# A change to a kernel

A Trainium2 kernel in raw Bass. Each change is traced through the code before it is run; then its result is given, and at the end why.

## The inputs

From the reference program:

~~~python
D_MODEL = 1024
BATCH = 1
SEQ = 512
DEPTH = 2
DEC_BATCH = 8
DEC_SEQ = 1
PAST_LEN = 512
PAGE_SIZE = 128
M_HEADS = 4
M_HEAD_DIM = 128
G_HEADS = 4
G_KEY_DIM = 64
G_VAL_DIM = 128
G_GATE_RANK = 16
G_GATE_TAU = 16.0
A_HEADS = 8
A_QK_DIM = 64
A_V_DIM = 128
CHUNK = 64
Q_BLOCK = 128
FFN_HIDDEN = 2816
CONV_WIDTH = 3
NORM_EPS = 1e-6
N_REC_LAYERS = (DEPTH + 1) // 2
N_ATT_LAYERS = DEPTH // 2
M_W = M_HEADS * M_HEAD_DIM
GK_W = G_HEADS * G_KEY_DIM
GV_W = G_HEADS * G_VAL_DIM
REC_IN_SIZES = (M_W, M_W, M_W, M_W, M_HEADS, M_HEADS, GK_W, GK_W, GV_W, GV_W, G_GATE_RANK)
REC_IN_W = sum(REC_IN_SIZES)
REC_OUT_W = M_W + GV_W
A_QK_W = A_HEADS * 2 * A_QK_DIM
A_V_W = A_HEADS * A_V_DIM
ATT_IN_W = 2 * A_QK_W + A_V_W
kernel_name = 'hybrid_mlstm_gla_diffattn_convffn_step'
~~~

The reference program's inputs, by name, type and shape:

~~~text
x_prompt: float32 [1, 512, 1024]
x_sample: float32 [8, 1, 1024]
state_mlstm_C: float32 [1, 8, 4, 128, 128]
state_mlstm_n: float32 [1, 8, 4, 128]
state_mlstm_m: float32 [1, 8, 4]
state_gla_S: float32 [1, 8, 4, 64, 128]
state_ffn_conv: float32 [2, 8, 2, 2816]
cache_k: float32 [1, 40, 128, 8, 128]
cache_v: float32 [1, 40, 128, 8, 128]
page_table: int32 [8, 4]
norm_mix_g: float32 [2, 1024]
norm_ffn_g: float32 [2, 1024]
rec_w_in: float32 [1, 1024, 3608]
rec_b_mgate: float32 [1, 8]
rec_w_gate_up: float32 [1, 16, 256]
rec_b_gate: float32 [1, 256]
rec_m_norm_g: float32 [1, 128]
rec_g_norm_g: float32 [1, 128]
rec_w_out: float32 [1, 1024, 1024]
att_w_in: float32 [1, 1024, 3072]
att_q_norm_g: float32 [1, 64]
att_k_norm_g: float32 [1, 64]
att_lambda_q1: float32 [1, 64]
att_lambda_k1: float32 [1, 64]
att_lambda_q2: float32 [1, 64]
att_lambda_k2: float32 [1, 64]
att_out_norm_g: float32 [1, 128]
att_w_out: float32 [1, 1024, 1024]
ffn_w_up: float32 [2, 1024, 2816]
ffn_w_gate: float32 [2, 1024, 2816]
ffn_conv_w: float32 [2, 3, 2816]
ffn_conv_b: float32 [2, 2816]
ffn_w_down: float32 [2, 2816, 1024]
~~~

## The kernel

This version passes the check below. Parts that the changes do not touch are left out, as marked.

~~~python
import math
from contextlib import ExitStack
import concourse.bass as bass
import numpy as np
from concourse import mybir
P = 128
D_MODEL, T, B = 1024, 512, 8
NT = T + B
HALF = NT // 2
KT = D_MODEL // P
M_HEADS, G_PAIRS, A_HEADS, A_QK = 4, 2, 8, 64
G_KEY = 64
FFN = 2816
# ... lines 14 to 19 left out
LC_G = 64
NC_G = T // LC_G
SUB = 16
# ... lines 23 to 31 left out
FIRST_SLABS = [28, 0, 4, 8, 12]
# ... lines 33 to 51 left out
    at, out = 0, {}
# ... lines 53 to 56 left out
class Steps:
    def __init__(self, sem, names):
        self.sem, self.names = sem, names.split()
        self.n = len(self.names)
    def at(self, name, r=0):
        return r * self.n + self.names.index(name) + 1
    def all(self, r):
        return r * self.n
def build(nc, a):
    F32, F32R, I32 = mybir.dt.float32, mybir.dt.float32r, mybir.dt.int32
    ALU, ACT, AX = mybir.AluOpType, mybir.ActivationFunctionType, mybir.AxisListType
    V, S, G, TE = nc.vector, nc.scalar, nc.gpsimd, nc.tensor
    ds = bass.ds
    ctx = ExitStack()
    with ctx:
# ... lines 72 to 79 left out
        def sem(name):
            return ctx.enter_context(nc.semaphore(name))
# ... lines 82 to 97 left out
        at = [norm_at]
# ... lines 99 to 101 left out
        at = [region]
# ... lines 103 to 114 left out
        at = [work]
# ... lines 116 to 122 left out
        at = [work]
# ... lines 124 to 130 left out
        kv = place("kv", [P, B, P], at=at)
# ... lines 132 to 142 left out
        at = [region]
        lx = place("lx", [P, 8, SUB, SUB], at=at)
        dg = place("dg", [P, 4, 512], at=at)
        ke = place("ke", [P, NC_G, 3, 48], at=at)
        g_vt = place("g_vt", [64, 2, NC_G, P], at=at)
        g_s = place("g_s", [P, P], at=at)
        assert at[0] <= region + 16 * NT * 4, at[0] - region - 16 * NT * 4
        at = [work]
        log_a = place("log_a", [P, G_PAIRS, NT], at=at)
        bc = place("bc", [P, T], at=at)
        sub0 = place("sub0", [P, NC_G, 4], at=at)
        a_end = place("a_end", [P, NC_G], at=at)
        a_s = place("a_s", [P, B], at=at)
        g_qs = place("g_qs", [P, T], at=at)
        g_qd = place("g_qd", [P, T], at=at)
        g_kd = place("g_kd", [P, T], at=at)
        g_att = place("g_att", [64, 2, NC_G, LC_G], at=at)
        g_kdt = place("g_kdt", [64, NC_G, P], at=at)
# ... lines 161 to 163 left out
        at = [region]
# ... lines 165 to 167 left out
        at = [region]
# ... lines 169 to 175 left out
        at = [region]
# ... lines 177 to 184 left out
        qs = place("qs", [P, A_HEADS, B], at=at)
        ks = place("ks", [P, A_HEADS, B], at=at)
# ... lines 187 to 210 left out
        qd = place("qd", [P, A_HEADS, P], at=at)
        at = [region]
# ... lines 213 to 217 left out
        ps = ctx.enter_context(nc.psum_tensor("ps", [P, 8, 512], F32))
# ... lines 219 to 221 left out
        def c_(name):
            for table, t in ((CONSTS, cst), (CONSTS_REC, crec), (CONSTS_ATT, catt)):
                cols = columns(table)[0]
                if name in cols:
                    return t[:, cols[name][0]:cols[name][1]]
        def half(bank, h):
            return ps[:, bank + h, 0:HALF]
        def pair(bank):
            return ps[:, bank:bank + 2, 0:HALF]
        def two(ap):
            return ap.rearrange("p (a t) -> p a t", a=2)
        IDENT, ONES = c_("ident"), c_("ones")
# ... lines 234 to 242 left out
        c_out, cs_out, gs_out, gss_out = sem("c_out"), sem("cs_out"), sem("gs_out"), sem("gss_out")
        conv_out = sem("conv_out")
        dg_out, diag_in = sem("dg_out"), sem("diag_in")
# ... lines 246 to 249 left out
        nA = Steps(sem("norm_act"), "sq0 sq1 sq2 sq3 sq4 sq5 sq6 sq7 lr rms hi0 hi1 hi2 hi3 hi4 hi5 hi6 hi7")
        nD = Steps(sem("norm_dve"), "n0 lo0 n1 lo1 n2 lo2 n3 lo3 n4 lo4 n5 lo5 n6 lo6 n7 lo7")
        nP = Steps(sem("norm_pe"), "s0 s1 s2 s3 s4 s5 s6 s7")
        gtD = Steps(sem("gate_dve"), "f i neg lf b m lfm ms ri a nm r20 r21 r22 r23 s0 s1 s2 mo0")
        gtA = Steps(sem("gate_act"), "exp ln acol")
        gtP = Steps(sem("gate_pe"), "acol")
        mP = Steps(sem("mlstm_pe"), "bc0 bc1 bc2 bcs scores vtr ktr num0 st0 num1 st1 num2 st2 num3 st3 kb qb dens ssq")
        mA = Steps(sem("mlstm_act"), "ws wi en e kt vt gate abs abs_s sq lr rms")
        mD = Steps(sem("mlstm_dve"), "em qw ve p cn0 cn1 cn2 cn3 nend den rden h vw kw nw ns nq kv cs cq hs dn rd hs2 t mix")
        hA, hD = Steps(sem("mlstm_out_act"), "hi"), Steps(sem("mlstm_out_dve"), "lo")
        mG = Steps(sem("mlstm_pool"), "dk cw dq")
        lP = Steps(sem("decay_pe"), "up")
        lA = Steps(sem("decay_act"), "exp ln")
# ... lines 263 to 272 stand in the diff
        NEXT = "sqq lrq rq kr sqk vr lrk rk vt ssq ssk vtr qn kn"
        def both(engine, names):
            last = " ".join(n for n in names.split() if n not in NEXT.split())
            return Steps(sem("att_" + engine), names), Steps(sem("last_" + engine), last)
        aP, zP = both("pe", "s0 qb s1 ssq t0 v0 s2 t1 v1 s3 t2 v2 t3 v3 st ssk sso mb vtr pv")
        aA, zA = both("act", "sqq ex0 qb ex1 lrq rq att0 ex2 att1 kr sqk ex3 att2 att3 sqo vr lrk rk lro ro se vt")
        aD, zD = both("dve", "m0 x0 nx0 r0 rc0 e0 a0 m1 x1 nx1 mul0 red0 r1 rc1 e1 a1 m2 x2 nx2 mul1 red1 r2 rc2 e2 a2 "
                      "m3 x3 nx3 mul2 red2 r3 rc3 e3 a3 mul3 red3 smax dmx qn kn msv sub mix oall lall")
        aG = Steps(sem("att_pool"), "qd ks vs")
        bP = Steps(sem("first_pe"), "sqs ssq ssk vtr")
        bA = Steps(sem("first_act"), "sqs lrs rqs sqq lrq rq kr sqk vr lrk rk vt")
        bD = Steps(sem("first_dve"), "qs qn kn")
        lamP = Steps(sem("lam_pe"), "sum")
        lamA = Steps(sem("lam_act"), "exp")
        lamD = Steps(sem("lam_dve"), "prod sub lam c0 c1 go")
        tP = Steps(sem("soft_pe"), "new ssq")
        tA = Steps(sem("soft_act"), "ex sq lr rms hi")
        tD = Steps(sem("soft_dve"), "zero new0 new1 newc mt d1 d2 l1 l2 r o1 v1 o2 o3 c1 a mix lo")
        eA = Steps(sem("heads_act"), "hi0 hi1 hi2")
        eD = Steps(sem("heads_dve"), "lo0 lo1 lo2")
        block = ctx.enter_context(nc.Block())
        def wait(eng, steps, name, r=0):
            eng.wait_ge(steps.sem, steps.at(name, r))
# ... lines 296 to 298 left out
        def _(sp):
# ... lines 300 to 323 left out
            for p in range(G_PAIRS):
                wait(sp, gA, "dgc3", p)
                wait(sp, gG, "za", p)
                for hh in range(2):
                    sp.dma_start(a["blocks"][p, hh].rearrange("(q m) x -> m q x", m=4),
                                 dg[hh::32, :, :]).then_inc(dg_out, 16)
                sp.wait_ge(dg_out, 32 * (p + 1))
                for j in range(4):
                    t = slice(SUB * j, SUB * (j + 1))
                    src = a["blocks"][p].rearrange("h (c j) (u s t) -> j u s h c t", c=NC_G, u=2, t=SUB)[j // 2, j % 2]
                    for hh in range(2):
                        sp.dma_start(g_att[t, hh, :, t], src[:, hh]).then_inc(diag_in, 16)
# ... lines 336 to 342 left out
            def load_page(cache, buf, landed_, b, j, free=None):
# ... lines 344 to 346 left out
                sp.dma_start(buf[:, j, :], a[cache][page]).then_inc(landed_[j], 16)
# ... lines 348 to 369 left out
        def _(pe):
            def multiply(name, hi, lo, i, s, bank, k_at, ks, first, last, ready=None):
                f = FIRST[name]
                buf = (f + s) % 2
# ... lines 374 to 440 left out
            for h in range(M_HEADS):
# ... lines 442 to 455 left out
                for bank, row in ((0, r_intra), (1, r_inter), (6, r_negm)):
                    TE.matmul(ps[:, bank, :], SEL[0:4, h, :], row[:, :], start=True, stop=True).then_inc(mP.sem, 1)
                TE.matmul(ps[:, 4, 0:3 * B], SEL[0:4, h, :], r_s[:, :], start=True, stop=True).then_inc(mP.sem, 1)
                for c in range(NC_M):
                    t = slice(c * P, (c + 1) * P)
                    ins = TE.matmul(ps[:, 7, t], k[:, t], q[:, t], start=True, stop=True)
                ins.then_inc(mP.sem, 1)
                for bank, rows in ((5, v), (4, k)):
                    if bank == 4:
                        wait(pe, mA, "ws", h)
                    for c in range(NC_M):
                        ins = TE.transpose(ps[:, bank, c * P:(c + 1) * P], rows[:, c * P:(c + 1) * P], IDENT)
# ... lines 468 to 472 left out
                for c in range(NC_M):
                    t = slice(c * P, (c + 1) * P)
# ... lines 475 to 502 left out
                wait(pe, mD, "kv", h)
# ... lines 504 to 506 left out
                part(5)
            pe.wait_ge(mD.sem, mD.all(M_HEADS))
            pe.wait_ge(drained, S_REC_IN)
            for p in range(G_PAIRS):
                for n in range(2):
                    ins = TE.matmul(half(2 * p, n), c_("w_gate_up")[64:80, p * P:(p + 1) * P],
                                    gates[64:80, n * HALF:(n + 1) * HALF], start=True, stop=True)
            ins.then_inc(lP.sem, 1)
            wait(pe, lD, "z")
# ... lines 516 to 539 stand in the diff
                        ins = TE.transpose(ps[0:64, bank, (c % 4) * P:(c % 4 + 1) * P],
# ... lines 541 to 574 stand in the diff
                    r = slice(64 * hh, 64 * hh + 64)
                    for b in range(B):
                        ins = TE.matmul(ps[:, hh, 256 + b:257 + b], g_ss[r, b, :], z[r, 16 + p, T + b:T + b + 1],
                                        start=True, stop=True)
                ins.then_inc(gP.sem, 1)
                for hh in range(2):
                    wait(pe, gA, f"sq{hh}", p)
                    wait(pe, gD, f"h{hh}", p)
                    bank = (4, 6)[hh]
                    for n in range(2):
                        ins = TE.matmul(half(bank, n), ONES, sq[:, hh, n * HALF:(n + 1) * HALF], start=True, stop=True)
                    ins.then_inc(gP.sem, 1)
# ... lines 587 to 598 left out
            HALVES = c_("ones_half")
            def sums(bank, n, steps):
                for g in range(2):
                    ins = TE.matmul(half(bank, g), HALVES, sq3[:, n, g * HALF:(g + 1) * HALF], start=True, stop=True)
# ... lines 603 to 619 left out
            def head(h, u, r_=None, first=False, last=False):
# ... lines 621 to 626 left out
                def scores(i):
                    for c in range(2):
                        g = slice(64 * c, 64 * c + 64)
# ... lines 630 to 648 left out
                if first:
                    wait(pe, bA, "vt")
                else:
                    wait(pe, aA, "vt", h - 1)
                part(0, 0, 2)
                if first:
                    wait(pe, bA, "rqs")
                    wait(pe, aG, "qd", 0)
                else:
                    wait(pe, aD, "lall", h - 1)
                    wait(pe, aG, "qd", h)
# ... lines 660 to 664 left out
                wait(pe, sA_, "ex0", r)
# ... lines 666 to 758 left out
        def _(act):
# ... lines 760 to 790 left out
            def rec_step(n):
# ... lines 792 to 797 left out
                bank = 2 * (n % 4) if n < len(FIRST_SLABS) else 2
                S.copy(two(out), pair(bank)).then_inc(drained, 1)
            def nothing(i, s):
                pass
            def ffn(layer):
                name = f"ffn{layer}"
                def drain(i, s):
# ... lines 805 to 807 left out
                    if s % 2 == 0:
                        S.copy(two(ub[:, s // 2, 2:2 + NT]), pair(2 * (s % 4))).then_inc(fA.sem, 1)
                        S.copy(conv_end[:, ds(m, 1), :] if not isinstance(m, int) else conv_end[:, m:m + 1, :],
                               ps[:, 2 * s + 1:2 * s + 2, HALF - 2 - B:HALF]).then_inc(fA.sem, 1)
                        act.wait_ge(fD.sem, fD.at("s0", r))
# ... lines 813 to 830 left out
            S.activation(f_log[:, :], f_neg[:, :], ACT.Exp).then_inc(gtA.sem, 1)
# ... lines 832 to 836 left out
            S.copy(a_col[:, :, :], ps[:, 7, 0:4 * NC_M].rearrange("p (c h) -> p c h", h=4)).then_inc(gtA.sem, 1)
            for h in range(M_HEADS):
                first = len(FIRST_SLABS) + PER_HEAD * h
                wait(act, mP, "bcs", h)
                S.activation(w_s[:, :, :].rearrange("p a b -> p (a b)"), ps[:, 4, 0:3 * B], ACT.Exp).then_inc(mA.sem, 1)
                S.activation(w_int[:, :], ps[:, 1, :], ACT.Exp).then_inc(mA.sem, 1)
                if h:
                    wait(act, mD, "mix", h - 1)
                S.activation(e_negm[:, :], ps[:, 6, :], ACT.Exp).then_inc(mA.sem, 1)
                wait(act, mD, "em", h)
                for c in range(NC_M):
                    ins = S.activation(e_mat[:, c, :], e_mat[:, c, :], ACT.Exp, bias=a_col[:, c, h:h + 1])
                ins.then_inc(mA.sem, 1)
                wait(act, mP, "ktr", h)
                S.copy(k_tok[:, :, :].rearrange("p c k -> p (c k)"), ps[:, 4, :]).then_inc(mA.sem, 1)
                S.copy(v_tok[:, :, :].rearrange("p c k -> p (c k)"), ps[:, 5, :]).then_inc(mA.sem, 1)
# ... lines 853 to 861 left out
                act.sem_inc(mA.sem, 1)
# ... lines 863 to 873 left out
                rsqrt(two(rstd[:, :]), pair(4), P, mA, "lr", h).then_inc(mA.sem, 1)
                rec_step(first + 5)
            act.wait_ge(slab_done, S_REC_IN)
            wait(act, mD, "mix", M_HEADS - 1)
            S.copy(h_hi[:, 0:4, :], z[:, 12:16, :]).then_inc(hA.sem, 1)
            wait(act, lD, "neg")
            S.activation(ln_t[:, :, :], ln_t[:, :, :], ACT.Exp).then_inc(lA.sem, 1)
            wait(act, lA, "exp")
            S.activation(ln_t[:, :, :], ln_t[:, :, :], ACT.Ln, bias=one[:, :]).then_inc(lA.sem, 1)
# ... lines 883 to 904 stand in the diff
                    for j in range(1, 4):
                        r, t = slice(0, SUB * j), slice(SUB * j, SUB * (j + 1))
# ... lines 907 to 920 stand in the diff
                for hh in range(2):
                    wait(act, gD, f"hs{hh}", p)
                    S.activation(sq[:, hh, :], g_h[:, hh, :], ACT.Square).then_inc(gA.sem, 1)
                for hh in range(2):
                    wait(act, gP, f"ssq{hh}", p)
                    if hh:
                        wait(act, gD, "t0", p)
                    rsqrt(two(rstd[:, :]), pair((4, 6)[hh]), P, gA, f"lr{hh}", p).then_inc(gA.sem, 1)
                for hh in range(2):
                    wait(act, gD, f"mix{hh}", p)
                    S.copy(h_hi[:, 4 + 2 * p + hh, :], hn[:, hh, :]).then_inc(gA.sem, 1)
# ... lines 932 to 939 left out
            S.activation(lam[:, 2:4], ps[:, 0, 0:2], ACT.Exp).then_inc(lamA.sem, 1)
# ... lines 941 to 951 left out
            S.copy(two(kraw[:, :]), pair(0)).then_inc(bA.sem, 1)
# ... lines 953 to 955 left out
            S.copy(two(vn[:, :]), pair(0)).then_inc(bA.sem, 1)
# ... lines 957 to 960 left out
            S.copy(v_t2[:, 0, :, :].rearrange("p c v -> p (c v)"), ps[:, 0, :]).then_inc(bA.sem, 1)
            def head(h, u, i, h0, last=False):
                sP_, sA_, sD_, r = (zP, zA, zD, 0) if last else (aP, aA, aD, h)
                def exps(k):
                    wait(act, sD_, f"nx{k}", r)
                    for c in range(2):
                        ins = S.activation(e_att[:, k % 2, c, 0:(k + 1) * P], ps[:, 2 + c, 0:(k + 1) * P], ACT.Exp,
                                           bias=mx[:, k % 2, c:c + 1], scale=A_QK ** -0.5, accum_out=sm[:, k % 2, c:c + 1])
                    ins.then_inc(sA_.sem, 1)
                def copy_t(k):
                    wait(act, sP_, f"t{k}", r)
                    S.copy(at_t[:, k % 2, 0:(k + 1) * P], ps[:, 4, 0:(k + 1) * P]).then_inc(sA_.sem, 1)
                if not last:
                    S.activation(sq3[:, 0, :], zq_of(h + 1), ACT.Square).then_inc(sA_.sem, 1)
                exps(0)
                wait(act, sP_, "qb", r)
                S.copy(qb[:, :].rearrange("p (n k) -> p n k", n=2), ps[:, 6:8, :]).then_inc(sA_.sem, 1)
                exps(1)
# ... lines 979 to 984 left out
                if not last:
                    n0 = F_KV + 2 * (h + 1)
                    act.wait_ge(slab_done, n0 + 1)
                    S.copy(two(kraw[:, :]), pair(0)).then_inc(sA_.sem, 1)
# ... lines 989 to 991 left out
                if last:
                    S.copy(h_hi[:, 0:4, 0:T], zq[:, 0:4, 0:T]).then_inc(eA.sem, 1)
                copy_t(2)
                copy_t(3)
                if last:
                    S.copy(h_hi[:, 4:7, 0:T], zq[:, 4:7, 0:T]).then_inc(eA.sem, 1)
                wait(act, sP_, "v3", r)
                S.activation(sq3[:, 2, 0:T], ps[:, 5, :], ACT.Square).then_inc(sA_.sem, 1)
                if not last:
# ... lines 1001 to 1003 left out
                    S.copy(two(vn[:, :]), pair(0)).then_inc(sA_.sem, 1)
# ... lines 1005 to 1010 left out
                flat = s_sc[:, :, :].rearrange("p j k -> p (j k)")
                S.activation(flat, flat, ACT.Exp, scale=A_QK ** -0.5).then_inc(sA_.sem, 1)
# ... lines 1013 to 1038 left out
        def _(dve):
# ... lines 1040 to 1085 left out
                        dve.wait_ge(fD.sem, fD.at("t0", r))
# ... lines 1087 to 1090 left out
                        dve.wait_ge(fD.sem, fD.at("s1", r))
# ... lines 1092 to 1149 left out
            def cols_(ap, n):
                return ap.unsqueeze(1).to_broadcast([P, n, ap.shape[1]])
            for h in range(M_HEADS):
# ... lines 1153 to 1160 left out
                V.tensor_tensor(e_mat[:, :, :], ps[:, 0, :].rearrange("p (c t) -> p c t", c=NC_M),
                                cols_(c_("causal_T"), NC_M), ALU.add).then_inc(mD.sem, 1)
                wait(dve, mA, "wi", h)
                V.tensor_tensor(q_w[:, :], q[:, 0:T], w_int[:, :], ALU.mult).then_inc(mD.sem, 1)
                wait(dve, mA, "vt", h)
# ... lines 1166 to 1172 left out
                flat = e_mat[:, :, :].rearrange("p c t -> p (c t)")
# ... lines 1174 to 1177 left out
                for c in range(NC_M):
# ... lines 1179 to 1183 left out
                    else:
                        wait(dve, mD, f"cn{c - 1}", h)
                        V.scalar_tensor_tensor(out=c_n[:, :], in0=c_n[:, :], scalar=w_int[:, (c + 1) * P - 1:(c + 1) * P],
                                               in1=ps[:, c % 2, 0:2 * P], op0=ALU.mult, op1=ALU.add).then_inc(mD.sem, 1)
# ... lines 1188 to 1202 left out
                V.tensor_tensor(n_s[:, h, :], nw[:, :], k_ws[:, :], ALU.add).then_inc(mD.sem, 1)
# ... lines 1204 to 1208 left out
                V.tensor_tensor(kv[:, :, :], row4, rows(v_ws[:, :], P), ALU.mult).then_inc(mD.sem, 1)
                wait(dve, mG, "cw", h)
                wait(dve, mD, "kv", h)
                V.tensor_tensor(c_s[:, :, :], c_s[:, :, :], kv[:, :, :], ALU.add).then_inc(mD.sem, 1)
# ... lines 1213 to 1215 left out
                V.tensor_tensor(kv[:, :, :], c_s[:, :, :], row0, ALU.mult).then_inc(mD.sem, 1)
                wait(dve, mD, "cq", h)
                V.tensor_reduce(hnum_s[:, :], kv[:, :, :], AX.X, ALU.add).then_inc(mD.sem, 1)
# ... lines 1219 to 1232 left out
            V.tensor_tensor(h_lo[:, 0:4, :], z[:, 12:16, :], h_hi[:, 0:4, :].bitcast(F32), ALU.subtract).then_inc(hD.sem, 1)
# ... lines 1234 to 1237 left out
            for p in range(G_PAIRS):
                ins = V.tensor_scalar(two(log_a[:, p, :]), pair(2 * p), p_("b_gate", p, 1), None, ALU.add)
            ins.then_inc(lD.sem, 1)
            wait(dve, lD, "z")
            V.scalar_tensor_tensor(out=ln_t[:, :, :], in0=log_a[:, :, :], scalar=-1.0, in1=log_a[:, :, :], op0=ALU.mult,
                                   op1=ALU.min).then_inc(lD.sem, 1)
            wait(dve, lA, "ln")
            V.scalar_tensor_tensor(out=log_a[:, :, :], in0=log_a[:, :, :], scalar=0.0, in1=ln_t[:, :, :], op0=ALU.min,
                                   op1=ALU.subtract).then_inc(lD.sem, 1)
            wait(dve, lD, "lf")
            V.tensor_scalar(log_a[:, :, :], log_a[:, :, :], 1.0 / 16.0, None, ALU.mult).then_inc(lD.sem, 1)
            V.tensor_scalar(z[:, 16:18, :], z[:, 16:18, :], float(G_KEY) ** -0.5, None, ALU.mult).then_inc(lD.sem, 1)
            V.memset(sub0[:, :, :], 0.0).then_inc(lD.sem, 1)
            wait(dve, lD, "sub0")
            mask = c_("diag_mask")
            for p in range(G_PAIRS):
                q, k = z[:, 16 + p, :], z[:, 18 + p, :]
# ... lines 1255 to 1260 stand in the diff
                    .then_inc(gD.sem, 1)
                wait(dve, gD, "sb", p)
                V.tensor_tensor(g_qs[:, :].rearrange("p (j t) -> p j t", t=SUB),
                                bc[:, :].rearrange("p (j t) -> p j t", t=SUB),
                                rows(sub0[:, :, :].rearrange("p c j -> p (c j)"), SUB), ALU.subtract).then_inc(gD.sem, 1)
                V.tensor_tensor(ke[:, :, :, :], sub0[:, :, 1:4].unsqueeze(3).to_broadcast([P, NC_G, 3, 48]),
                                bc_c[:, :, 0:48].unsqueeze(2).to_broadcast([P, NC_G, 3, 48]), ALU.subtract).then_inc(gD.sem, 1)
                wait(dve, gD, "ke", p)
# ... lines 1269 to 1313 stand in the diff
                    V.tensor_copy(g_h[:, hh, 0:LC_G], ps[:, 4 + hh, 0:LC_G]).then_inc(gD.sem, 1)
                for hh in range(2):
                    wait(dve, gP, "os", p)
                    V.tensor_copy(g_h[:, hh, T:NT], ps[:, hh, 256:256 + B]).then_inc(gD.sem, 1)
                for hh in range(2):
                    wait(dve, gA, f"rms{hh}", p)
                    V.tensor_tensor(g_h[:, hh, :], g_h[:, hh, :], rstd[:, :], ALU.mult).then_inc(gD.sem, 1)
                    wait(dve, gD, f"t{hh}", p)
                    V.scalar_tensor_tensor(out=hn[:, hh, :], in0=g_h[:, hh, :], scalar=p_("g_g"), in1=z[:, 24 + 2 * p + hh, :],
                                           op0=ALU.mult, op1=ALU.mult).then_inc(gD.sem, 1)
                    wait(dve, gA, f"hi{hh}", p)
                    c = 4 + 2 * p + hh
                    V.tensor_tensor(h_lo[:, c, :], hn[:, hh, :], h_hi[:, c, :].bitcast(F32), ALU.subtract).then_inc(gD.sem, 1)
# ... lines 1327 to 1334 left out
            V.tensor_tensor(lam[:, 0:1], lam[:, 2:3], lam[:, 3:4], ALU.subtract).then_inc(lamD.sem, 1)
            wait(dve, lamD, "sub")
            V.tensor_scalar(lam[:, 0:1], lam[:, 0:1], LAM_INIT, None, ALU.add).then_inc(lamD.sem, 1)
# ... lines 1338 to 1342 left out
            def at_(t, h, w=slice(0, NT)):
                return t[:, h, w] if isinstance(h, int) else t[:, ds(h, 1), w].rearrange("p o t -> p (o t)")
            wait(dve, bA, "rqs")
            V.scalar_tensor_tensor(out=qs[:, :, :], in0=zq[:, :, T:NT], scalar=p_("g_q"), in1=qs_t[:, :, :], op0=ALU.mult,
# ... lines 1347 to 1355 left out
            def head(h, u, i, h0, last=False):
                sP_, sA_, sD_, r = (zP, zA, zD, 0) if last else (aP, aA, aD, h)
                def stats(k):
                    wait(dve, sP_, f"s{k}", r)
                    s = ps[:, 2:4, :]
                    V.tensor_tensor(s[:, :, k * P:(k + 1) * P], s[:, :, k * P:(k + 1) * P], cols_(c_("causal"), 2),
                                    ALU.add).then_inc(sD_.sem, 1)
# ... lines 1363 to 1366 left out
                def combine(k):
                    b = k % 2
                    w = slice(0, (k + 1) * P)
                    wait(dve, sA_, f"ex{k}", r)
# ... lines 1371 to 1378 left out
                    V.scalar_tensor_tensor(out=a_att[:, b, w], in0=e_att[:, b, 0, w], scalar=rs[:, b, 0:1],
                                           in1=e_att[:, b, 1, w], op0=ALU.mult, op1=ALU.subtract).then_inc(sD_.sem, 1)
                def page(j):
# ... lines 1382 to 1388 left out
                    V.tensor_reduce(s_sc[:, j, :], s_prod[:, :].rearrange("p (h d) -> p h d", d=A_QK), AX.X,
                                    ALU.add).then_inc(sD_.sem, 1)
# ... lines 1391 to 1433 left out
            for n, (first_, end_) in enumerate(((0, 4), (4, 7), (7, 8))):
                wait(dve, eA, f"hi{n}")
                V.tensor_tensor(h_lo[:, first_:end_, 0:T], zq[:, first_:end_, 0:T], h_hi[:, first_:end_, 0:T].bitcast(F32),
                                ALU.subtract).then_inc(eD.sem, 1)
# ... lines 1438 to 1454 left out
            V.tensor_tensor(w_past, m_, m_both, ALU.subtract).then_inc(tD.sem, 1)
            V.tensor_tensor(w_new, new, m_both, ALU.subtract).then_inc(tD.sem, 1)
            wait(dve, tA, "ex")
            V.tensor_tensor(total, l_, w_past, ALU.mult).then_inc(tD.sem, 1)
            wait(dve, tD, "l1")
            V.tensor_tensor(total, total, w_new, ALU.add).then_inc(tD.sem, 1)
# ... lines 1461 to 1467 left out
            V.tensor_tensor(out, out, new, ALU.add).then_inc(tD.sem, 1)
            wait(dve, tD, "o2")
            V.tensor_tensor(out, out, total, ALU.mult).then_inc(tD.sem, 1)
            wait(dve, tD, "o3")
            V.tensor_scalar(s_o2[:, :], halves(out, 1), lam[:, 0:1], None, ALU.mult).then_inc(tD.sem, 1)
            wait(dve, tD, "c1")
            V.tensor_tensor(s_o[:, :], halves(out, 0), s_o2[:, :], ALU.subtract).then_inc(tD.sem, 1)
# ... lines 1475 to 1478 left out
            V.tensor_tensor(h_lo[:, :, T:NT], s_o2[:, :].rearrange("p (b h) -> p h b", b=B), h_hi[:, :, T:NT].bitcast(F32),
                            ALU.subtract).then_inc(tD.sem, 1)
# ... lines 1481 to 1485 left out
        def _(pool):
            def times_rows(out, a_, row, n):
                return G.tensor_tensor(out, a_, row.unsqueeze(2).to_broadcast([P, B, n]), ALU.mult)
            def spread(out, row, n=B):
                return G.tensor_tensor(out, IDENT.unsqueeze(1).to_broadcast([P, n, P]),
                                       row.unsqueeze(2).to_broadcast([P, n, P]), ALU.mult)
# ... lines 1492 to 1518 left out
            pool.dma_start(a["o_n"], n_end[:, :]).then_inc(outs, 16)
            pool.dma_start(a["o_ns"], n_s[:, :, :]).then_inc(outs, 16)
            pool.wait_ge(mD.sem, mD.all(M_HEADS))
            pool.wait_ge(drained, S_REC_IN)
            for p in range(G_PAIRS):
                if p:
                    pool.wait_ge(gD.sem, gD.all(p))
                    G.memset(g_att[:, :, :, :], 0.0).then_inc(gG.sem, 1)
                else:
# ... lines 1528 to 1534 stand in the diff
                pool.dma_start(g_ss[:, :, :], a["state_s"][:, p]).then_inc(g_s_in, 16)
                for hh in range(2):
                    ins = spread(g_dv[:, hh, :, :], z[:, 20 + 2 * p + hh, T:NT])
                ins.then_inc(gG.sem, 1)
                wait(pool, gA, "as", p)
                pool.wait_ge(g_s_in, 16 * (p + 1))
                times_rows(g_ss[:, :, :], g_ss[:, :, :], a_s[:, :], P).then_inc(gG.sem, 1)
                wait(pool, gD, "c7", p)
                pool.dma_start(a["o_s"][:, p], g_s[:, :]).then_inc(gs_out, 16)
                wait(pool, gD, "ss", p)
                pool.dma_start(a["o_ss"][:, p], g_ss[:, :, :]).then_inc(gss_out, 16)
            pool.wait_ge(gs_out, 16 * G_PAIRS)
            pool.wait_ge(gss_out, 16 * G_PAIRS)
# ... lines 1548 to 1554 left out
            def head(h, u, first=False):
                if first:
                    wait(pool, bD, "qs")
                else:
                    wait(pool, aP, "qb", h - 1)
                row = qs[:, :, h] if isinstance(h, int) else qs[:, :, ds(h, 1)].rearrange("p h o -> p (h o)")
                spread(qd[:, :, :], row, A_HEADS).then_inc(aG.sem, 1)
# ... lines 1562 to 1565 left out
                one_head = slice(h, h + 1) if isinstance(h, int) else ds(h, 1)
                G.tensor_copy(ks[:, one_head, :], kn[:, u:u + 1, T:NT]).then_inc(aG.sem, 1)
# ... lines 1568 to 1591 left out
            pool.wait_ge(gss_out, 16 * G_PAIRS)
# ... lines 1593 to 1608 left out
def constants():
    f = np.float32
    i = np.arange(P)
    before = (i[:, None] <= i[None, :])
# ... lines 1613 to 1617 left out
    half_sum = np.zeros((P, 32), f)
    half_sum[lo, 0] = half_sum[~lo, 1] = 1
# ... lines 1620 to 1630 left out
def kernel(**inputs):
# ... lines 1632 to 1684 left out
    for n, t in arrays.items():
        aps[n] = nc.dram_tensor(f"in_{n}", t.shape, mybir.dt.from_np(t.dtype), kind="ExternalInput").ap()
    for n, shape in outs.items():
        aps[n] = nc.dram_tensor(f"out_{n}", shape, mybir.dt.float32, kind="ExternalOutput").ap()
    aps["blocks"] = nc.dram_tensor("blocks", (G_PAIRS, 2, 16, 512), mybir.dt.float32, kind="Internal").ap()
# ... lines 1690 to 1696 left out
    s1 = o["o_conv_s1"].transpose(0, 3, 2, 1).reshape(2, B, FFN)
# ... lines 1698 to 1706 left out
~~~

## The check

Each version is built for the chip and then run in the instruction-level simulator with its race detector on. The run must end, and the outputs must be finite and agree with the reference within bounds. A version can fail by a data race, a semaphore race, a deadlock, NaN or inf, wrong values, a read of memory that it has not written, or a refusal by the build. The simulator fills memory that was never written with NaN and refuses most reads of bytes that still belong to an earlier tile.

## Change 1, to the kernel above

~~~diff
--- before.py
+++ after.py
@@ -263,10 +263,14 @@
         lD = Steps(sem("decay_dve"), "z neg lf la q8 sub0")
         fA = Steps(sem("ffn_act"), "u tail gelu hi")
         fD = Steps(sem("ffn_dve"), "t0 t1 s1 t2 s0 prod lo")
-        gP = Steps(sem("gla_pe"), "dg0 dg1 dg2 dg3 off vt kdt o0 s0 o1 s1 o2 s2 o3 s3 o4 s4 o5 s5 o6 s6 o7 s7 vb os ssq0 ssq1")
-        gA = Steps(sem("gla_act"), "eb qe aend kend ex0 dgc0 ex1 dgc1 ex2 dgc2 ex3 dgc3 ke at vt kdt as o0 o1 sq0 sq1 lr0 rms0 lr1 rms1 hi0 hi1")
-        gD = Steps(sem("gla_dve"), "bc sb qe ke kem kend x0 xm0 xk0 xq0 x1 xm1 xk1 xq1 x2 xm2 xk2 xq2 x3 xm3 xk3 xq3 qs qd ks kd "
-                   "c0 c1 c2 c3 c4 c5 c6 c7 kv ss h0 h1 hs0 hs1 t0 mix0 lo0 t1 mix1 lo1")
+        def each(names, n):
+            return " ".join(names.replace("#", str(i)) for i in range(n))
+        gP = Steps(sem("gla_pe"), "vt kdt " + each("dg# o# s#", NC_G) + " off vb oi os ssq0 ssq1")
+        gA = Steps(sem("gla_act"), "eb vt qe aend ke kend ex0 ex1 kdt as ex2 dgc0 ex3 ex4 dgc1 ex5 ex6 dgc2 ex7 dgc3 at o0 o1 "
+                   "sq0 sq1 lr0 rms0 lr1 rms1 hi0 hi1")
+        gD = Steps(sem("gla_dve"), "bc sb qe ke kem kend " + " ".join(
+            ("x# xm# x$ xm$ " + ("qs ks qd kd " if n == 0 else "") + "xk# xq# c# xk$ xq$ c$").replace("#", str(2 * n)).replace(
+                "$", str(2 * n + 1)) for n in range(4)) + " kv ss h0 h1 hs0 hs1 t0 mix0 lo0 t1 mix1 lo1")
         gG = Steps(sem("gla_pool"), "za dv sa")
         small = Steps(sem("small"), "one eps")
         pads = Steps(sem("pads"), "pad")
@@ -516,24 +520,6 @@
             for p in range(G_PAIRS):
                 if p:
                     pe.wait_ge(gD.sem, gD.all(p))
-                for n in range(4):
-                    wait(pe, gD, f"xq{n}", p)
-                    flat = lx[:, :, :, :].rearrange("p b s t -> p (b s t)")
-                    for m in range(4):
-                        ins = TE.matmul(ps[32 * m:32 * m + 32, n, :], c_("half_sum"), flat[:, 512 * m:512 * m + 512],
-                                        start=True, stop=True)
-                    ins.then_inc(gP.sem, 1)
-                wait(pe, gD, "qs", p)
-                wait(pe, gD, "ks", p)
-                for hh in range(2):
-                    r = slice(64 * hh, 64 * hh + 64)
-                    for c in range(NC_G):
-                        for j in range(1, 4):
-                            at_ = c * LC_G + j * SUB
-                            ins = TE.matmul(ps[0:SUB * j, 4 + hh, at_:at_ + SUB], ke[r, c, j - 1, 0:SUB * j],
-                                            g_qs[r, at_:at_ + SUB], start=True, stop=True)
-                ins.then_inc(gP.sem, 1)
-                wait(pe, gA, "dgc1", p)
                 for hh in range(2):
                     for c in range(NC_G):
                         bank = (6, 0)[hh] + c // 4
@@ -541,34 +527,56 @@
                                            z[:, 20 + 2 * p + hh, c * LC_G:(c + 1) * LC_G], IDENT)
                 ins.then_inc(gP.sem, 1)
                 wait(pe, gD, "kd", p)
-                wait(pe, gA, "dgc3", p)
                 for c in range(NC_G):
                     ins = TE.transpose(ps[0:64, 2 + c // 4, (c % 4) * P:(c % 4 + 1) * P],
                                        g_kd[:, c * LC_G:(c + 1) * LC_G], IDENT)
                 ins.then_inc(gP.sem, 1)
-                wait(pe, gA, "at", p)
+                wait(pe, gA, "vt", p)
                 wait(pe, gA, "kdt", p)
-                pe.wait_ge(diag_in, 8 * 16 * (p + 1))
                 for c in range(NC_G):
+                    wait(pe, gD, f"xq{c}", p)
+                    if c in (4, 6):
+                        wait(pe, gA, f"dgc{c // 2 - 2}", p)
+                    flat = lx[:, 4 * (c % 2):4 * (c % 2) + 4, :, :].rearrange("p b s t -> p (b s t)")
+                    for m in range(2):
+                        row = 32 * (2 * (c % 2) + m)
+                        ins = TE.matmul(ps[row:row + 32, 2 + c // 2 % 2, :], c_("half_sum"), flat[:, 512 * m:512 * m + 512],
+                                        start=True, stop=True)
+                    ins.then_inc(gP.sem, 1)
+                    for hh in range(2):
+                        r = slice(64 * hh, 64 * hh + 64)
+                        for j in range(1, 4):
+                            at_ = c * LC_G + j * SUB
+                            TE.matmul(ps[0:SUB * j, 4 + hh, at_:at_ + SUB], ke[r, c, j - 1, 0:SUB * j],
+                                      g_qs[r, at_:at_ + SUB], start=True, stop=True)
                     t = slice(c * LC_G, (c + 1) * LC_G)
                     if c:
                         wait(pe, gD, f"c{c - 1}", p)
-                    for hh in range(2):
-                        r = slice(64 * hh, 64 * hh + 64)
-                        ins = TE.matmul(ps[:, 4 + hh, t], g_vt[:, hh, c, :], g_att[:, hh, c, :], start=True, stop=True)
-                        if c:
+                        for hh in range(2):
+                            r = slice(64 * hh, 64 * hh + 64)
                             ins = TE.matmul(ps[:, 6 + hh, t], g_s[r, :], g_qd[r, t], start=True, stop=True)
-                    ins.then_inc(gP.sem, 1)
+                        ins.then_inc(gP.sem, 1)
+                    else:
+                        pe.sem_inc(gP.sem, 1)
                     for hh in range(2):
                         r = slice(64 * hh, 64 * hh + 64)
                         ins = TE.matmul(ps[r, c % 2, 0:P], g_kdt[:, c, r], g_vt[:, hh, c, :], start=True, stop=True)
                     ins.then_inc(gP.sem, 1)
+                pe.sem_inc(gP.sem, 1)
                 wait(pe, gG, "dv", p)
+                wait(pe, gA, "dgc3", p)
                 for n in range(2):
                     for hh, half_ones in ((0, c_("ones_lo")), (1, c_("ones_hi"))):
                         ins = TE.matmul(ps[:, 2 + n, :], half_ones,
                                         g_dv[:, hh, 4 * n:4 * n + 4, :].rearrange("p b v -> p (b v)"),
                                         start=hh == 0, stop=hh == 1)
+                ins.then_inc(gP.sem, 1)
+                wait(pe, gA, "at", p)
+                pe.wait_ge(diag_in, 8 * 16 * (p + 1))
+                for c in range(NC_G):
+                    for hh in range(2):
+                        ins = TE.matmul(ps[:, 4 + hh, c * LC_G:(c + 1) * LC_G], g_vt[:, hh, c, :], g_att[:, hh, c, :],
+                                        start=True, stop=True)
                 ins.then_inc(gP.sem, 1)
                 wait(pe, gD, "ss", p)
                 for hh in range(2):
@@ -883,22 +891,43 @@
             for p in range(G_PAIRS):
                 wait(act, gD, "bc", p)
                 S.activation(g_qd[:, :], bc[:, :], ACT.Exp).then_inc(gA.sem, 1)
+                wait(act, gP, "vt", p)
+                for hh in range(2):
+                    bank = (6, 0)[hh]
+                    ins = S.copy(g_vt[:, hh, :, :].rearrange("p (n c) v -> p n (c v)", n=2), ps[0:64, bank:bank + 2, :])
+                ins.then_inc(gA.sem, 1)
                 wait(act, gD, "qe", p)
                 S.activation(g_qs[:, :], g_qs[:, :], ACT.Exp).then_inc(gA.sem, 1)
                 S.activation(a_end[:, :], bc[:, LC_G - 1::LC_G], ACT.Exp).then_inc(gA.sem, 1)
-                wait(act, gD, "kend", p)
-                S.activation(g_kd[:, :], g_kd[:, :], ACT.Exp).then_inc(gA.sem, 1)
-                flat = lx[:, :, :, :].rearrange("p b s t -> p (b s t)")
-                if p:
-                    act.wait_ge(gss_out, 16)
-                for n in range(4):
-                    wait(act, gD, f"xm{n}", p)
-                    S.activation(flat, flat, ACT.Exp).then_inc(gA.sem, 1)
-                    wait(act, gP, f"dg{n}", p)
-                    S.copy(dg[:, n, :], ps[:, n, :]).then_inc(gA.sem, 1)
                 wait(act, gD, "kem", p)
                 S.activation(ke[:, :, :, :].rearrange("p c j s -> p (c j s)"),
                              ke[:, :, :, :].rearrange("p c j s -> p (c j s)"), ACT.Exp).then_inc(gA.sem, 1)
+                wait(act, gD, "kend", p)
+                S.activation(g_kd[:, :], g_kd[:, :], ACT.Exp).then_inc(gA.sem, 1)
+                if p:
+                    act.wait_ge(gss_out, 16)
+                def exps(i):
+                    wait(act, gD, f"xm{i}", p)
+                    flat = lx[:, 4 * (i % 2):4 * (i % 2) + 4, :, :].rearrange("p b s t -> p (b s t)")
+                    S.activation(flat, flat, ACT.Exp).then_inc(gA.sem, 1)
+                def blocks(n):
+                    wait(act, gP, f"dg{2 * n + 1}", p)
+                    S.copy(dg[:, n, :], ps[:, 2 + n % 2, :]).then_inc(gA.sem, 1)
+                exps(0)
+                exps(1)
+                wait(act, gP, "kdt", p)
+                S.copy(g_kdt[:, :, :].rearrange("p (n c) v -> p n (c v)", n=2), ps[0:64, 2:4, :]).then_inc(gA.sem, 1)
+                S.activation(a_s[:, :], log_a[:, p, T:NT], ACT.Exp).then_inc(gA.sem, 1)
+                exps(2)
+                blocks(0)
+                exps(3)
+                exps(4)
+                blocks(1)
+                exps(5)
+                exps(6)
+                blocks(2)
+                exps(7)
+                blocks(3)
                 wait(act, gP, "off", p)
                 wait(act, gG, "za", p)
                 for hh in range(2):
@@ -907,14 +936,6 @@
                         ins = S.copy(g_att[r, hh, :, t],
                                      ps[r, 4 + hh, :].rearrange("p (c t) -> p c t", c=NC_G)[:, :, t])
                 ins.then_inc(gA.sem, 1)
-                wait(act, gP, "vt", p)
-                for hh in range(2):
-                    bank = (6, 0)[hh]
-                    ins = S.copy(g_vt[:, hh, :, :].rearrange("p (n c) v -> p n (c v)", n=2), ps[0:64, bank:bank + 2, :])
-                ins.then_inc(gA.sem, 1)
-                wait(act, gP, "kdt", p)
-                S.copy(g_kdt[:, :, :].rearrange("p (n c) v -> p n (c v)", n=2), ps[0:64, 2:4, :]).then_inc(gA.sem, 1)
-                S.activation(a_s[:, :], log_a[:, p, T:NT], ACT.Exp).then_inc(gA.sem, 1)
                 for hh in range(2):
                     wait(act, gP, "o7", p)
                     S.copy(g_h[:, hh, LC_G:T], ps[:, 6 + hh, LC_G:T]).then_inc(gA.sem, 1)
@@ -1255,6 +1276,12 @@
                 q_t = q[:, 0:T].rearrange("p (c t) -> p c t", c=NC_G)
                 k_t = k[:, 0:T].rearrange("p (c t) -> p c t", c=NC_G)
                 bc_c = bc[:, :].rearrange("p (c t) -> p c t", c=NC_G)
+                def block_rows(ap, i):
+                    return ap[:, i * LC_G:(i + 1) * LC_G].rearrange("p (b t) -> p b t", t=SUB).unsqueeze(2)\
+                        .to_broadcast([P, 4, SUB, SUB])
+                def block_cols(ap, i):
+                    return ap[:, i * LC_G:(i + 1) * LC_G].rearrange("p (b t) -> p b t", t=SUB).unsqueeze(3)\
+                        .to_broadcast([P, 4, SUB, SUB])
                 V.tensor_tensor_scan(bc[:, :], c_("reset_g"), log_a[:, p, 0:T], 0.0, ALU.mult, ALU.add).then_inc(gD.sem, 1)
                 wait(dve, gD, "bc", p)
                 V.tensor_copy(sub0[:, :, 1:4], bc[:, :].rearrange("p (c j t) -> p c j t", c=NC_G, j=4)[:, :, 0:3, SUB - 1])\
@@ -1269,45 +1296,54 @@
                 V.tensor_scalar(ke[:, :, :, :], ke[:, :, :, :], 0.0, None, ALU.min).then_inc(gD.sem, 1)
                 V.tensor_tensor(g_kd[:, :].rearrange("p (c t) -> p c t", c=NC_G),
                                 bc_c[:, :, LC_G - 1:LC_G].to_broadcast([P, NC_G, LC_G]), bc_c, ALU.subtract).then_inc(gD.sem, 1)
-                for n in range(4):
-                    def block_rows(ap):
-                        return ap[:, n * P:(n + 1) * P].rearrange("p (b t) -> p b t", t=SUB).unsqueeze(2)\
-                            .to_broadcast([P, 8, SUB, SUB])
-                    def block_cols(ap):
-                        return ap[:, n * P:(n + 1) * P].rearrange("p (b t) -> p b t", t=SUB).unsqueeze(3)\
-                            .to_broadcast([P, 8, SUB, SUB])
-                    if n:
-                        wait(dve, gP, f"dg{n - 1}", p)
-                    V.tensor_tensor(lx[:, :, :, :], block_rows(bc), block_cols(bc), ALU.subtract).then_inc(gD.sem, 1)
-                    wait(dve, gD, f"x{n}", p)
-                    flat = lx[:, :, :, :].rearrange("p b s t -> p b (s t)")
-                    V.tensor_tensor(flat, flat, cols_(mask, 8), ALU.add).then_inc(gD.sem, 1)
-                    wait(dve, gA, f"ex{n}", p)
-                    V.tensor_tensor(lx[:, :, :, :], lx[:, :, :, :], block_cols(k), ALU.mult).then_inc(gD.sem, 1)
-                    wait(dve, gD, f"xk{n}", p)
-                    V.tensor_tensor(lx[:, :, :, :], lx[:, :, :, :], block_rows(q), ALU.mult).then_inc(gD.sem, 1)
-                V.tensor_tensor(g_qs[:, :], g_qs[:, :], q[:, 0:T], ALU.mult).then_inc(gD.sem, 1)
-                V.tensor_tensor(g_qd[:, :], g_qd[:, :], q[:, 0:T], ALU.mult).then_inc(gD.sem, 1)
-                wait(dve, gA, "ke", p)
-                V.tensor_tensor(ke[:, :, :, :], ke[:, :, :, :], k_t[:, :, 0:48].unsqueeze(2).to_broadcast([P, NC_G, 3, 48]),
-                                ALU.mult).then_inc(gD.sem, 1)
-                V.tensor_tensor(g_kd[:, :], g_kd[:, :], k[:, 0:T], ALU.mult).then_inc(gD.sem, 1)
-                for c in range(NC_G):
+                def differences(i):
+                    if i >= 2:
+                        wait(dve, gP, f"dg{i - 2}", p)
+                    buf = lx[:, 4 * (i % 2):4 * (i % 2) + 4, :, :]
+                    V.tensor_tensor(buf, block_rows(bc, i), block_cols(bc, i), ALU.subtract).then_inc(gD.sem, 1)
+                    wait(dve, gD, f"x{i}", p)
+                    flat = buf.rearrange("p b s t -> p b (s t)")
+                    V.tensor_tensor(flat, flat, cols_(mask, 4), ALU.add).then_inc(gD.sem, 1)
+                def products(i):
+                    buf = lx[:, 4 * (i % 2):4 * (i % 2) + 4, :, :]
+                    wait(dve, gA, f"ex{i}", p)
+                    V.tensor_tensor(buf, buf, block_cols(k, i), ALU.mult).then_inc(gD.sem, 1)
+                    wait(dve, gD, f"xk{i}", p)
+                    V.tensor_tensor(buf, buf, block_rows(q, i), ALU.mult).then_inc(gD.sem, 1)
+                def state(c):
                     wait(dve, gP, f"s{c}", p)
                     if c == 0:
                         if p:
                             dve.wait_ge(gs_out, 16)
                         V.tensor_copy(g_s[:, :], ps[:, 0, 0:P]).then_inc(gD.sem, 1)
                     else:
+                        wait(dve, gP, f"o{c}", p)
                         wait(dve, gD, f"c{c - 1}", p)
                         V.scalar_tensor_tensor(out=g_s[:, :], in0=g_s[:, :], scalar=a_end[:, c:c + 1],
                                                in1=ps[:, c % 2, 0:P], op0=ALU.mult, op1=ALU.add).then_inc(gD.sem, 1)
+                for i in range(0, NC_G, 2):
+                    differences(i)
+                    differences(i + 1)
+                    if i == 0:
+                        wait(dve, gA, "qe", p)
+                        V.tensor_tensor(g_qs[:, :], g_qs[:, :], q[:, 0:T], ALU.mult).then_inc(gD.sem, 1)
+                        wait(dve, gA, "ke", p)
+                        V.tensor_tensor(ke[:, :, :, :], ke[:, :, :, :],
+                                        k_t[:, :, 0:48].unsqueeze(2).to_broadcast([P, NC_G, 3, 48]), ALU.mult)\
+                            .then_inc(gD.sem, 1)
+                        V.tensor_tensor(g_qd[:, :], g_qd[:, :], q[:, 0:T], ALU.mult).then_inc(gD.sem, 1)
+                        wait(dve, gA, "kend", p)
+                        V.tensor_tensor(g_kd[:, :], g_kd[:, :], k[:, 0:T], ALU.mult).then_inc(gD.sem, 1)
+                    for n in (i, i + 1):
+                        products(n)
+                        state(n)
                 wait(dve, gP, "vb", p)
                 V.tensor_tensor(g_kv[:, :, :], ps[:, 2:4, :].rearrange("p n (b k) -> p (n b) k", k=P), rows(k[:, T:NT], P),
                                 ALU.mult).then_inc(gD.sem, 1)
                 wait(dve, gG, "sa", p)
                 wait(dve, gD, "kv", p)
                 V.tensor_tensor(g_ss[:, :, :], g_ss[:, :, :], g_kv[:, :, :], ALU.add).then_inc(gD.sem, 1)
+                wait(dve, gP, "oi", p)
                 for hh in range(2):
                     wait(dve, gA, f"o{hh}", p)
                     V.tensor_tensor(g_h[:, hh, LC_G:T], g_h[:, hh, LC_G:T], ps[:, 4 + hh, LC_G:T], ALU.add)
@@ -1528,7 +1564,7 @@
                     pool.wait_ge(c_out, 16 * M_HEADS)
                     pool.wait_ge(cs_out, 16 * M_HEADS)
                     G.memset(g_att[:, :, :, :], 0.0).then_inc(gG.sem, 1)
-                wait(pool, gP, "dg3", p)
+                wait(pool, gP, f"dg{NC_G - 1}", p)
                 pool.wait_ge(dg_out, 32 * (p + 1))
                 if p:
                     pool.wait_ge(gss_out, 16)
~~~

### Trace

1. Diff inventory.
   - Names: gP, gA and gD get new orders.
   - PE: `vt`/`kdt` transposes move to the front. Per chunk come dg (banks 2, 3), off-diagonal (4, 5), o (6, 7) and s (0, 1). Two `pe.sem_inc` are added. `vb` then precedes `oi`.
   - ACT: g_vt and g_kdt copies move earlier. Exponentials run on half of lx, and the dg copies interleave.
   - DVE: helpers over lx halves. The state update interleaves with a new wait on `o{c}`, and there is a new wait on `oi`.
   - Pool: waits on `dg7` instead of `dg3`.

2. Do the names match the increments? With base 0, PE gives vt=1, kdt=2, dg0=3, o0=4, s0=5, dg1=6, o1=7, s1=8, dg7=24, o7=25, s7=26, off=27, vb=28, oi=29, os=30, ssq0=31, ssq1=32. ACT code gives eb, vt, qe, aend, ke, kend, ex0, ex1, kdt, as, ex2, dgc0, ex3, ex4, dgc1, ex5, ex6, dgc2, ex7, dgc3, at, which is the list. DVE gives x0 xm0 x1 xm1 qs ks qd kd xk0 xq0 c0 xk1 xq1 c1, then x2 and on. All three counts agree.

3. Is there a cycle? ACT `kdt` needs PE `kdt`, which needs DVE `kd`, which needs ACT `kend`. `ex2` needs `xm2`, which needs `dg0`, which needs `xq0` and ACT `kdt`, both earlier. PE c=4 needs `dgc0`, which needs dg1. `ex4` needs dg2, which needs `ex2`. PE c=6 needs `dgc1`, which needs dg3; `ex7` needs dg5. `vb` needs `dv`, after dg7 and dg_out, and dg_out follows dgc3. No cycle.

4. lx halves: `differences(2)` writes blocks 0 to 3 after dg0, and `differences(7)` writes 4 to 7 after dg5. Each half is 4·256=1024 elements, which is two 512-wide matmuls. Rows are 32·(2·(c%2)+m) and the column group is n=c//2. Chunk 5 lands in rows 64 and 96 of dg[:,2], the old layout, so the block DMA indices still fit.

5. Banks 2 and 3: the transposes are copied before dg0 by the wait on ACT `kdt`. Chunks 0, 1 use bank 2; 2, 3 bank 3; 4, 5 bank 2 after dgc0; 6, 7 bank 3 after dgc1; `vb` after dgc3. ACT reads one bank while PE writes the other. Closed.

6. Banks 0, 1, 6 and 7: are the early transposes safe? At p=0, `wait(pe, lD, "z")` covers the gate reads in banks 0 to 3, and `mD.all(M_HEADS)` with `drained` precedes them. At p=1, `gD.all(1)` follows `lo1`, hence ACT `hi1` and the norm reads. The chunk loop waits on ACT `vt`. State bank c%2 is reused at c=2 after `c1`, which follows `c0`. Banks 4 and 5 go off-diagonal, ACT `at`, then `oi` after `at`, with DVE waiting on `oi`. Closed.

7. Is g_s overwritten under a read? PE reads it for chunk c, and DVE rewrites it after `wait(dve, gP, f"o{c}", p)`. a_end is read at c=1 after s1, and PE had already waited on ACT `kdt`, past `aend`. g_qs, ke and g_qd are multiplied before `xq0`, on which PE waits. Closed.

8. g_kdt was formerly copied after ACT's wait on `za`, behind Pool's c_out and cs_out waits. Now it is copied before `za`. From work, g_att spans 12544 to 16640 and g_kdt 16640 to 20736. Whether a DMA source of the mLSTM part lies there depends on lines 124 to 130 and on DVE waits in 1234 to 1237, which are left out. It stays open.

9. g_h is now written after o7 without PE's diag_in wait. Its place is in lines 161 to 167, left out. Pool's waits on the last dg and on dg_out before it fills g_dv and g_ss suggest that those two share lx and dg. No overlap of g_h with dg is shown.

10. Now the two bare increments. At c=0 the code is `ins.then_inc(gP.sem, 1)` for dg0, six off-diagonal matmuls, then `pe.sem_inc(gP.sem, 1)` for o0. At the end it is `ins.then_inc` for s7, then `pe.sem_inc` for off. The Trainium skill's PSUM page says that a semaphore operation is run by the sequencer, which waits only for dispatch of earlier instructions, and is no completion signal. Can another wait be met by it?

11. Semaphore at 2: kdt has completed, and the dg0 matmuls are queued. Between them and the bare increment stand no waits for c=0, since `if c:` skips the one on `c-1`. The bare increment may land first and give 3. DVE's `wait(dve, gP, "dg0", p)` asks for 3, so `differences(2)` may write lx blocks 0 to 3 while dg0 still reads them. But DVE first passes `state(1)`, which waits on s1=8; all eight increments include dg0's, since no later one can come before `c1`. So this wait is covered by program order.

12. s0=5 needs dg0, the bare one and s0 itself. PE stops at dg1's `xq1` and can add dg1=6 only after that; `xq1` follows `c0` on DVE, which waits on s0. So 5 needs all three. Closed for s0.

13. The last chunk: before s7 completes the count is 25. PE has no wait between the s7 matmuls and the bare increment for off. If it lands first the count is 26, which is exactly s7. DVE's `state(7)` waits on 26 and then reads `ps[:, 1, 0:P]`, which the s7 matmuls may still be writing. Its `o7` wait (25) and its `c6` wait do not help. Nothing later on DVE stands before that read.

14. The waits on `off` itself need 27, so all of s7 and the older matmuls are in. Only the s7 wait can be met by a different increment. ACT's mLSTM part also has a bare `act.sem_inc(mA.sem, 1)`, but the lines in front of it are left out, so it does not show that this form is tolerated.

15. Weighing: counts, banks, lx and g_s close. Left are the bare increment for off, which can satisfy the wait meant for s7, and the unseen placement of g_kdt. The first rests on printed lines and would be reported as a semaphore race; the second would be a data race. A simulator that retires PE's semaphore operations in order would let the version through, so the forecast is a semaphore race with moderate confidence.

Verdict before the run: it fails with a semaphore race (chance of passing: 42 in 100).

### Result

The version failed with a semaphore race.

~~~text
SemaphoreRace: PE (I-2986) increments semaphore 151:gla_pe from 26 to 27 and is not ordered after Pool (I-10580)'s wait for it >= 24, which can be met by PE (I-2974) (incremented it to 24) and also by this update: on hardware the wait may pass after either.
~~~

## Trying a fix

Step 13 found the bare `pe.sem_inc` for `off`: it is PE's 26 to 27. The message shows its reach is wider: Pool's wait for 24 is `dg7`. The repair here orders that increment behind `s7`, and ties the same slip at `o0` to a matmul's completion.

~~~diff
--- before.py
+++ after.py
@@ -548,6 +548,6 @@
                         for j in range(1, 4):
                             at_ = c * LC_G + j * SUB
-                            TE.matmul(ps[0:SUB * j, 4 + hh, at_:at_ + SUB], ke[r, c, j - 1, 0:SUB * j],
-                                      g_qs[r, at_:at_ + SUB], start=True, stop=True)
+                            ins = TE.matmul(ps[0:SUB * j, 4 + hh, at_:at_ + SUB], ke[r, c, j - 1, 0:SUB * j],
+                                            g_qs[r, at_:at_ + SUB], start=True, stop=True)
                     t = slice(c * LC_G, (c + 1) * LC_G)
                     if c:
@@ -558,9 +558,10 @@
                         ins.then_inc(gP.sem, 1)
                     else:
-                        pe.sem_inc(gP.sem, 1)
+                        ins.then_inc(gP.sem, 1)
                     for hh in range(2):
                         r = slice(64 * hh, 64 * hh + 64)
                         ins = TE.matmul(ps[r, c % 2, 0:P], g_kdt[:, c, r], g_vt[:, hh, c, :], start=True, stop=True)
                     ins.then_inc(gP.sem, 1)
+                wait(pe, gP, "s7", p)
                 pe.sem_inc(gP.sem, 1)
                 wait(pe, gG, "dv", p)
~~~

PE now waits for 26 before it adds 27, so `off` follows the increments that the waits for `dg7` and `s7` count. At `c` 0 the last off-diagonal matmul carries `o0`, behind `dg0` in PE's order. The counts stay at 32 per pair, and the new wait needs only increments already issued, so no deadlock follows. The main risk is a fault hidden so far, such as the early copy into `g_kdt` beside an unfinished output transfer. Chance of passing: 69 in 100.

The patched version passed the check.

The run confirms that the patched program passes, though it was not run on a chip. The wait for `s7` cures the fault. It holds PE until the `s7` matmuls complete, which putting `off` on chunk 7's last off-diagonal matmul would not have done. No run tested the `o0` hunk alone. By step 11 and step 12 that increment left no wait exposed, so it is not proven to be needed.

## Why change 1 failed

An increment that a wait did not count is safe when it is ordered after the wait, or after the increments that the wait counted. The bare one was ordered after neither: by the Trainium skill's PSUM page the sequencer waits only for dispatch.

The matmuls of o7 and s7 also follow dg7 without a completion wait, yet they are safe, since matmuls complete in program order. PE's wait on `c6` holds nothing back, as DVE issues `c6` before `xq7`. Before the change every increment of `gP` sat on a matmul or a transpose, so that order protected all its waits.

A chip is exposed too. From 23 the bare increment can pass ACT's `blocks(3)`, which could copy bank 3 while dg7 writes it. From 25 it can pass DVE's wait for s7, which then reads bank 1 early. Pool also waits on `dg_out`, but that follows ACT's possibly early copy.

The trace in hindsight. The forecast was right, and steps 10 and 13 decided it, though step 13 paired the bare increment for `off` with DVE's s7 wait instead of the reported Pool wait.
Step 14 is false in "Only the s7 wait can be met by a different increment": from 23 the bare increment gives 24, so the dg7 waits of Pool and ACT are exposed too.
Step 13's "before s7 completes the count is 25" need not hold: it can be 23 or 24.
Step 5 is false in "ACT reads one bank while PE writes the other": after an early 24, `blocks(3)` can read bank 3 during dg7. Step 15 is therefore false where it says that the banks close.
Step 15's doubt about in-order retirement is settled: the check reports the race anyway. Steps 8 and 9 rested on left-out lines; the patched version keeps both placements and passed, so neither hid a fault that the check finds.

To carry over. When a change puts a bare `sem_inc` behind engine instructions that increment the same semaphore, test every waited value from the last count known complete up to its own, on every engine, not only the value just below it.
